# A change to a kernel

A Trainium2 kernel in Tile. Each change is traced through the code before it is run; then its result is given, and at the end why.

## The inputs

From the reference program:

~~~python
D_MODEL = 1024
BATCH = 1
SEQ = 256
DEPTH = 2
HEAD_DIM = 64
EPS = 1e-6
SWA_Q_HEADS = 8
SWA_KV_HEADS = 2
SWA_GROUP = SWA_Q_HEADS // SWA_KV_HEADS
WINDOW = 128
BLOCK = 128
SWA_WIDTH = SWA_Q_HEADS * HEAD_DIM
KV_WIDTH = SWA_KV_HEADS * HEAD_DIM
SSM_WIDTH = D_MODEL // 2
SSM_GROUP_CH = 16
SSM_GROUPS = SSM_WIDTH // SSM_GROUP_CH
SSM_STATE = 64
DT_MIN = 0.001
DT_MAX = 0.1
EVEN_IN = SWA_WIDTH + 2 * KV_WIDTH + SSM_WIDTH
EVEN_MIX = SWA_WIDTH + SSM_WIDTH
SB_HEADS = D_MODEL // HEAD_DIM
SB_WIDTH = SB_HEADS * HEAD_DIM
SB_BLOCK = 128
D_FF = -(-8 * D_MODEL // (3 * 256)) * 256
N_EVEN = (DEPTH + 1) // 2
N_ODD = DEPTH // 2
DEPTH_2 = 1
M_HEADS = 4
M_HEAD_DIM = 128
M_WIDTH = M_HEADS * M_HEAD_DIM
CONV_W = 4
CHUNK = 128
A_HEADS = 8
A_HEAD_DIM = 64
A_WIDTH = A_HEADS * A_HEAD_DIM
DIL_PATTERNS = ((128, 1), (512, 4), (2048, 16))
N_BUCKETS = 32
MAX_DISTANCE = 2048
MIX_WIDTH = M_WIDTH + A_WIDTH
IN_COLS = 3 * M_WIDTH + 2 * M_HEADS + 3 * A_WIDTH
PEER_HEADS = 8
def setup_inputs(seed=0):
    out = dict(first_inputs(seed))
    for name, value in second_inputs(seed + 1).items():
        if name != "x":
            out[name + "_2"] = value
    return out
def setup_inputs(seed=0):
    import zlib
    import numpy as np
    out = dict(_drawn_inputs(seed))
    spreads = {}
    factors = {'even_norm': 7.186,
     'q_norm': 8.0,
     'k_norm': 8.0,
     'sinks': 4.777,
     'ssm_a_re': 8.0,
     'ssm_b_re': 3.072,
     'ssm_b_im': 3.118,
     'ssm_c_re': 3.052,
     'ssm_c_im': 3.043,
     'ssm_b_glu': 8.0,
     'odd_norm': 4.078,
     'norm1_g_2': 4.67,
     'conv_b_2': 6.433,
     'ig_b_2': 200.0,
     'mh_norm_g_2': 8.0,
     'skip_m_2': 8.0,
     'qn_g_2': 8.0,
     'kn_g_2': 8.0,
     'norm2_g_2': 8.0,
     'w_query_2': 5.814,
     'sub_keys1_2': 5.986,
     'sub_keys2_2': 5.9,
     'expert_u_2': 6.449,
     'expert_v_2': 5.792}
    for name, (base, spread) in spreads.items():
        noise = np.random.default_rng([zlib.crc32(name.encode()), seed]).standard_normal(out[name].shape)
        drawn = base * np.exp(spread * noise) if base else spread * noise
        out[name] = __import__('jax').numpy.asarray(drawn.astype(out[name].dtype))
    for name, factor in factors.items():
        out[name] = (out[name] * factor).astype(out[name].dtype)
    return out
~~~

## The kernel

This version passes the check below. Parts that the changes do not touch are left out, as marked.

~~~python
import math
from contextlib import ExitStack
import numpy as np
import concourse.bass as bass
import concourse.tile as tile
from concourse import mybir
from concourse._compat import with_exitstack
F32 = mybir.dt.float32
F32R = mybir.dt.float32r
BF16 = mybir.dt.bfloat16
I32 = mybir.dt.int32
U32 = mybir.dt.uint32
AF = mybir.ActivationFunctionType
OP = mybir.AluOpType
# ... lines 15 to 45 left out
def tile_kernel(ctx: ExitStack, tc: tile.TileContext, x, w, eu, ev, pp, cst, rows, ifb, wif, bias, wqk, subk, out, stage=99, dbg=None):
# ... lines 47 to 49 left out
    V = nc.vector
# ... lines 51 to 55 left out
    def cp(o, i):
        return A.activation(o, i, AF.Copy)
    def tt(o, a, b, op, e=None):
        return (e or V).tensor_tensor(o, a, b, op=op)
    def mul(o, a, b, e=None):
        return tt(o, a, b, OP.mult, e)
    def add(o, a, b, e=None):
        return tt(o, a, b, OP.add, e)
    def sub(o, a, b, e=None):
        return tt(o, a, b, OP.subtract, e)
# ... lines 66 to 68 left out
        return (e or V).tensor_scalar(o, a, s1, s2, op0=op0, op1=op1)
    def stt(o, a, s, b, op0, op1, **k):
        return V.scalar_tensor_tensor(o, a, s, b, op0=op0, op1=op1, **k)
    consts = ctx.enter_context(tc.tile_pool(name="consts", bufs=1))
    acts = ctx.enter_context(tc.tile_pool(name="acts", bufs=1))
    ring = ctx.enter_context(tc.tile_pool(name="ring", bufs=1))
    dram = ctx.enter_context(tc.tile_pool(name="dram", bufs=1, space=DRAM))
    psum = ctx.enter_context(tc.tile_pool(name="psum", bufs=1, space=PSUM))
    def bank(name="mm", bufs=4):
        return psum.tile([128, 512], F32, name=name, tag=name, bufs=bufs)
    class Stream:
        def __init__(self, ap, pool, nraw, tag, nh):
            self.ap, self.pool, self.nraw, self.tag, self.nh = ap, pool, nraw, tag, nh
            self.i = 0
            self.ahead = []
        def prefetch(self, into=None):
            self.ahead.append(self.load(into))
        def next(self):
            return self.ahead.pop(0) if self.ahead else self.load()
        def load(self, into=None):
            r = self.pool.tile([128, 1024], F32, name="raw", tag="raw", bufs=self.nraw)
            S.dma_start(r, self.ap[self.i])
            self.i += 1
            hi, lo = into or (ring.tile([128, 1024], F32R, name=n_, tag=n_, bufs=self.nh) for n_ in ("whi", "wlo"))
            cp(hi, r)
            self.last = sub(lo, r, hi.bitcast(F32))
            return hi, lo
    def split(hi, lo, src, eng_hi="a"):
        if eng_hi == "a":
            cp(hi, src)
        else:
            V.tensor_copy(hi, src)
        sub(lo, src, hi.bitcast(F32))
# ... lines 102 to 150 left out
    def transpose4(srcs, tag="mm"):
        p = bank(tag)
        for i, s_ in enumerate(srcs):
            T.transpose(p[:, i * 128:(i + 1) * 128], s_, ident)
        return p
    def prep(gain, kind, acc=None, chunks=(), bufs=(), table=None):
# ... lines 157 to 159 left out
        half = lambda i: slice(i * 512, (i + 1) * 512)
# ... lines 161 to 165 left out
        def parts(j, hf):
            return [(k, slice(j * 128, (j + 1) * 128), pb[j, hf][:, k % 4 * 128:(k % 4 + 1) * 128]) for k in range(4 * hf, 4 * hf + 4)]
# ... lines 168 to 176 left out
        def chunk_mm(j, hf, i):
            sl = slice(j * 128, (j + 1) * 128)
# ... lines 179 to 184 left out
        def xs(u):
            for j in range(2):
                sl = slice(j * 128, (j + 1) * 128)
# ... lines 188 to 216 left out
        else:
            while len(W.ahead) < n:
# ... lines 219 to 271 left out
    def rows_of(r, at=None, e=G):
# ... lines 273 to 281 left out
        cp(rb, p[:, 0:256])
# ... lines 283 to 293 left out
    def xs_block(n=512, tag="mm", hook=None, ps=None):
        per = 1024 // n
        for u in range(2 if ps else 0, 8 // per):
# ... lines 297 to 300 left out
            for kk in range(per):
                k = u * per + kk
                for j in range(2):
                    sl = slice(j * 128, (j + 1) * 128)
# ... lines 305 to 313 left out
    def out_chunks(acc, os, first, last):
        ws = [W.next() for _ in os]
        for j in range(2):
            sl = slice(j * 128, (j + 1) * 128)
            for i, (oh, ol) in enumerate(os):
                hi, lo = ws[i]
                for hf in range(2):
                    c = slice(hf * 512, (hf + 1) * 512)
# ... lines 322 to 325 left out
    def even_layer(_):
        es = ExitStack()
        sb = es.enter_context(tc.tile_pool(name="sb", bufs=1))
        at = st = sb
# ... lines 330 to 344 left out
        def exp_f32(o, x_):
            ni = st.tile([128, 16], I32, name="eni", tag="eni")
            nf, r_, q_ = (st.tile([128, 16], F32, name=n_, tag=n_) for n_ in ("enf", "er", "eq"))
# ... lines 348 to 350 left out
            V.tensor_copy(nf, ni)
            stt(r_, nf, -0.693359375, r_, OP.mult, OP.add)
            stt(r_, nf, 0.693359375 - math.log(2.0), r_, OP.mult, OP.add)
            ts(sc_, nf, 8388608.0, 127.0 * 8388608.0, OP.mult, OP.add)
            ts(q_, r_, 1.0 / math.factorial(9), None, OP.mult)
            for i_ in range(8, 0, -1):
                stt(q_, q_, 1.0 / math.factorial(i_), r_, OP.add, OP.mult)
# ... lines 358 to 382 left out
        def cmul(orr, oii, ar_, ai_, br_, bi_, shape, e=None):
# ... lines 384 to 396 left out
            sub(orr, t1, t2, e)
# ... lines 398 to 424 left out
        sub(t2, t2, t3)
# ... lines 426 to 430 left out
        for m in (2, 3):
# ... lines 432 to 434 left out
            pu.append(p)
# ... lines 436 to 449 left out
        with tc.issue_after(last_dg[0].ins):
# ... lines 451 to 460 left out
            while n < 64:
# ... lines 462 to 486 left out
        def outer(outs, j0, terms, tags, e):
            bj = lambda t: t[:, :, j0:j0 + LC, None].to_broadcast([128, 16, LC, 16])
            bm = lambda t: t[:, :, None, :].to_broadcast([128, 16, LC, 16])
            for i, (p1_, m1_, p2_, m2_, op) in enumerate(terms):
# ... lines 491 to 493 left out
                elif tags == "wk":
# ... lines 495 to 500 left out
                for h in range(2):
                    hs = slice(h * 64, (h + 1) * 64)
                    tt(outs[i][hs, :, :, h, :], q1[hs], q2[hs], op, e)
# ... lines 504 to 506 left out
        for h in range(2):
            hs = slice(h * 64, (h + 1) * 64)
            G.tensor_copy(cbd[hs, 0, :, h], c_re[hs])
            G.tensor_copy(cbd[hs, 1, :, h], cneg[hs])
        rho_t = sb.tile([128, 16, 64], F32, name="rho_t")
        cp(rho_t, rho[:, :, None].to_broadcast([128, 16, 64]))
# ... lines 513 to 530 left out
    def even_core(sb, r, qp, kvp, ssq, kn_g, sk, bcd, cbd, clr, clr0, clr1, u4, uP, ec, es_, rho_t, dbt):
# ... lines 532 to 539 left out
        at = [{}, {}]
# ... lines 541 to 558 left out
        def heads_T(j):
            js = slice(j * 128, (j + 1) * 128)
# ... lines 561 to 565 left out
            cp(kT[:, js], p[:, :128])
        def scores(j, b):
            n = 128 * (j + 1)
            js = slice(j * 128, (j + 1) * 128)
            per = 4 // (j + 1)
            pb = [bank("acc") for _ in range(2)]
            for a_ in range(2):
                rr = slice(a_ * 64, (a_ + 1) * 64)
# ... lines 574 to 578 left out
        def smax(j, b):
# ... lines 580 to 584 left out
            hs = slice(2 * per * b, 2 * per * (b + 1))
            mx, nm, e8 = (at[j][k][:, hs] for k in ("mx", "nm", "e8"))
            for a_ in range(2):
                V.tensor_reduce(mx[:, a_::2], pb[a_][:, 0:per * n].rearrange("p (i s) -> p i s", i=per), axis=AX.X, op=OP.max)
            stt(nm, mx, -1.0, nsk[:, hs], OP.mult, OP.min)
            add(e8, sk[:, hs], nm)
# ... lines 591 to 612 left out
        def probs_T(j, i):
            pt = sb.tile([128, 8, 128], F32, name="pt", tag="oq%d" % (2 + i))
            for q in range(2):
                p = transpose4([at[j]["sc"][:, 4 * q + k, i * 128:(i + 1) * 128] for k in range(4)], "acc")
                cp(pt[:, 4 * q:4 * q + 4], p.rearrange("p (h t) -> p h t", h=4))
# ... lines 618 to 624 left out
        def out_split(j):
            js = slice(j * 128, (j + 1) * 128)
            split(oh[:, :, js], ol[:, :, js], at[j]["po"].rearrange("p (c t) -> p c t", c=4))
        bct = [[sb.tile([128, 8, 128], F32, name="bct%d%d" % (i, q), tag="oq%d" % (2 * i + q)) for q in range(2)]
               for i in range(2)]
        def inputs_T(q):
            for i in range(2):
                p = transpose4([bcd[i][:, 4 * q + k].rearrange("p j h q -> p (j h q)") for k in range(4)])
                cp(bct[i][q // 2][:, 4 * (q % 2):4 * (q % 2) + 4, :], p.rearrange("p (s n) -> p s n", s=4))
# ... lines 634 to 642 left out
        def taps():
# ... lines 644 to 652 left out
            cp(tk[0], p.rearrange("p (m n) -> p m n", m=4))
        def taps_T():
            p = transpose4([tk[0][:, m] for m in range(4)])
            cp(kt, p.rearrange("p (s n) -> p s n", s=16))
        f2 = lambda t: t.rearrange("p s c -> p (s c)")
        hms = [None, None]
        def scan_ops(half):
            sr = slice(half * 8, half * 8 + 8)
# ... lines 661 to 671 left out
            return [
# ... lines 673 to 677 left out
                lambda: sub(g3, g3, g4),
# ... lines 679 to 683 left out
                lambda: tt(hm[:, 0, :, 1:64], v8(g1), v8(g3), OP.subtract),
                lambda: mul(g1, g2, esf),
                lambda: mul(g3, g4, ecf),
                lambda: tt(hm[:, 1, :, 1:64], v8(g1), v8(g3), OP.add),
            ]
        def run(ops):
            for f in ops:
# ... lines 691 to 711 left out
        def gelu(mp):
            m2 = slice(mp * 2, mp * 2 + 2)
            act(yg[:, m2], yT[:, m2], AF.Gelu_apprx_tanh)
            split(yh[:, m2], yl[:, m2], yg[:, m2])
# ... lines 716 to 773 left out
        acc = out_accum()
# ... lines 775 to 790 left out
        for m in range(4):
# ... lines 792 to 800 left out
            split(soh[:, m], sol[:, m], os_[:, m])
# ... lines 802 to 804 left out
    def ffn(nxt, gain, kind, table=None):
# ... lines 806 to 814 left out
        def gated_unit(pg, pu):
# ... lines 816 to 825 left out
            split(hh, hl, h)
            pend.append((hh, hl))
        for f in range(1, 22):
# ... lines 829 to 836 left out
            if f < 19 or f == 21:
                out_chunks(acc, [pend.pop(0)], f == 1, False)
        bufs = [tuple(sb.tile([128, 1024], F32R, name="%s%d" % (n_, i)) for n_ in ("nwh", "nwl")) for i in range(2)]
# ... lines 840 to 842 left out
    def odd_layer(nxt):
# ... lines 844 to 853 left out
        acc = out_accum()
        pend = None
        for c in range(9):
# ... lines 857 to 867 left out
            if pend is not None:
                cc = c - 1
                po = bank()
                for a in range(2):
                    hc = slice((2 * cc + a) * 64, (2 * cc + a + 1) * 64)
# ... lines 873 to 877 left out
                split(oh, ol, po[:, 0:256])
            if c < 8:
                zs = [bank(), bank()]
                for a in range(2):
                    r = slice(a * 64, (a + 1) * 64)
# ... lines 883 to 887 left out
            if c < 8:
                ws = []
                for a in range(2):
# ... lines 891 to 907 left out
                    ws.append(wt)
                cur = ws
            pend = cur if c < 8 else None
        bufs = [tuple(sb.tile([128, 1024], F32R, name="%s%d" % (n_, i)) for n_ in ("nwh", "nwl")) for i in range(2)]
# ... lines 912 to 914 left out
    def mix2(nxt):
# ... lines 916 to 947 left out
        at = [{}, {}]
# ... lines 949 to 955 left out
        def heads_T(j):
            for which, dst in ((0, aqT), (1, akT)):
                p = transpose4([at[j][which][:, 2 * i:2 * i + 2].rearrange("p a b -> p (a b)") for i in range(4)])
                cp(dst[:, :, j * 128:(j + 1) * 128], p.rearrange("p (c t) -> p c t", c=4))
        def scores(j, half):
# ... lines 961 to 965 left out
            hs = slice(4 * half, 4 * half + 4)
            for i in (2 * half, 2 * half + 1):
                for a in range(2):
                    p = bank("acc")
                    rr = slice(a * 64, (a + 1) * 64)
                    T.matmul(p[:, :n], aqT[rr, i, j * 128:(j + 1) * 128], akT[rr, i, :n], start=True, stop=True)
                    stt(sc[:, 2 * i + a], p[:, :n], 0.125, bias_t[:, 2 * i + a, 256 - n:], OP.mult, OP.add)
            V.tensor_reduce(nm[:, hs], sc[:, hs], axis=AX.X, op=OP.max, negate=True)
        def exps(j, half):
# ... lines 975 to 979 left out
            hs = slice(4 * half, 4 * half + 4)
            for h in range(4 * half, 4 * half + 4):
                act(sc[:, h], sc[:, h], AF.Exp, bias=nm[:, h:h + 1], accum_out=den[:, h:h + 1])
            V.reciprocal(rd[:, hs], den[:, hs])
# ... lines 984 to 986 left out
        def probs_T(j, i):
            pt = wk.tile([128, 8, 128], F32, name="pt", tag="nxn", bufs=2)
            for q in range(2):
                p = transpose4([at[j]["sc"][:, 4 * q + k, i * 128:(i + 1) * 128] for k in range(4)], "acc")
                cp(pt[:, 4 * q:4 * q + 4], p.rearrange("p (h t) -> p h t", h=4))
# ... lines 992 to 1001 left out
        def out_split(j):
            js = slice(j * 128, (j + 1) * 128)
            split(aoh[:, :, js], aol[:, :, js], at[j]["po"].rearrange("p (c t) -> p c t", c=4))
# ... lines 1005 to 1007 left out
        split(wih, wil, wif_r)
# ... lines 1009 to 1025 left out
        def silu(m):
            act(cT[:, m], cy.pop(m), AF.Silu, bias=cvt[:, 16 + m:17 + m])
# ... lines 1028 to 1032 left out
        def gates():
# ... lines 1034 to 1038 left out
            gp.append(p)
# ... lines 1040 to 1050 left out
        def gates_scan():
            stt(ls, fg, 0.0, ab, OP.min, OP.subtract)
            V.tensor_tensor_scan(bcum, reset, ls, 0.0, op0=OP.mult, op1=OP.add)
            sub(ra, ig, bcum)
# ... lines 1055 to 1063 left out
        def gates_col():
            p = bank("acc")
            for i, s_ in enumerate((ra[:, 0:128], ra[:, 128:256], em[:, 0:128], em[:, 128:256], iw, w0)):
                T.transpose(p[:, i * 4:(i + 1) * 4], s_, ident[:4, :4])
# ... lines 1068 to 1072 left out
        def qk(h):
# ... lines 1074 to 1076 left out
            cp(qT[:, h], p[:, 0:256])
# ... lines 1078 to 1092 left out
        def state():
            for hp in range(2):
# ... lines 1095 to 1098 left out
                cp(cst1[:, 2 * hp:2 * hp + 2], p[:, 0:258].rearrange("p (h d) -> p h d", h=2))
        def decay(c):
            t0 = slice(c * 128, (c + 1) * 128)
# ... lines 1102 to 1114 left out
        def chunk(c):
            t0 = slice(c * 128, (c + 1) * 128)
            D = ch[c]["D"]
            ht = sb.tile([128, 4, 129], F32, name="ht", tag="ht", bufs=2)
            for hp in range(2):
# ... lines 1120 to 1124 left out
                if c == 0:
                    cp(ht[:, 2 * hp:2 * hp + 2], p3)
# ... lines 1127 to 1135 left out
        def chunk_norm(c):
# ... lines 1137 to 1141 left out
            tt(dn, dn, col[:, 2 + c], OP.max)
# ... lines 1143 to 1169 left out
        def gated_T(c):
            hn = ch[c]["hn"]
            t0 = slice(c * 128, (c + 1) * 128)
            p = transpose4([hn[:, h * 128:(h + 1) * 128] for h in range(4)])
            split(yh_[:, :, t0], yl_[:, :, t0], p.rearrange("p (c t) -> p c t", c=4))
# ... lines 1175 to 1181 left out
        with tc.manual_schedule(engines={mybir.EngineType.PE, mybir.EngineType.DVE, mybir.EngineType.Activation}):
# ... lines 1183 to 1187 left out
            kp = xs_block(512, "acc", hooks((), (F(lambda: rbs.append(rows_of(r))),)))
# ... lines 1189 to 1198 left out
            p2 = conv_mm()
            silu(1)
            gates()
            heads_T(0)
            heads(1)
            conv(2, p2)
# ... lines 1205 to 1208 left out
            ps = xs_block(512, "mm", hooks((F(silu, 3), F(A.preload_act_table_set, "natural_log_exp_and_others"), F(gates_ev), F(scores, 0, 0)),
# ... lines 1210 to 1214 left out
            ps = xs_block(512, "mm", hooks((F(qk, 0), F(qk, 1), F(gates_col), F(scaled, 0, 1)), (F(qk, 2), F(qk, 3), F(exps, 1, 0)),
# ... lines 1216 to 1219 left out
            ps = xs_block(512, "mm", hooks((F(state), F(decay, 1), F(scaled, 1, 1)), (F(chunk, 0), F(probs_T, 0, 0), F(chunk_norm, 0)),
# ... lines 1221 to 1245 left out
        bufs = [tuple(sb.tile([128, 1024], F32R, name="%s%d" % (n_, i)) for n_ in ("nwh", "nwl")) for i in range(2)]
        nxt = prep("norm2", "ws", acc, [(yh_[:, k], yl_[:, k]) for k in range(1, 4)], bufs)
        es.close()
        return nxt
    def finish_early():
        for j in range(2):
            S.dma_start(out[j * 128:(j + 1) * 128, :], xt[j])
    steps = [even_layer, lambda n: ffn(n, "odd_norm", "xs", "natural_log_exp_and_others"), odd_layer, lambda n: ffn(n, "norm1", "xs"), mix2]
    W_START = [0, 20, 86, 118, 184]
    only = dbg.get("only")
    V.memset(ones, 1.0)
    if only == 5:
        W.i = 216
        steps = []
    elif only is not None:
        W.i = W_START[only]
        nxt = None
        if only:
            nxt = prep(GAINS[only], "xs" if only in (2, 4) else "ws")
            late_consts()
        steps[only](nxt)
        finish_early()
        p1.close()
        return
    if only == 5:
        late_consts()
    nxt = None
    for i, f in enumerate(steps):
        nxt = f(nxt)
        if stage == i + 1:
            finish_early()
            p1.close()
            return
    if only == 5:
        nxt = prep("norm2", "ws")
    rc = consts.tile([128, 2], F32, name="rc")
    G.tensor_copy(rc, nxt[0])
    xd = dram.tile([256, 1024], F32, name="xd")
    for j in range(2):
        S.dma_start(xd[j * 128:(j + 1) * 128, :], xt[j])
    p1.close()
    p2 = ctx.enter_context(tc.tile_pool(name="p2", bufs=1))
    iota = C("iota")
    NB = 2
    EB = 128 // NB
    GS = [None] * NB
    GS[0] = p2.tile([128, EB, 256], F32, name="gs0", tag="gs0")
    g1 = ExitStack()
    p3 = g1.enter_context(tc.tile_pool(name="p3", bufs=1))
    scs = p3.tile([128, 4096], F32, name="scs")
    nh, nl = (p3.tile([128, 8, 256], F32R, name=n_) for n_ in ("nh", "nl"))
    one_p = p3.tile([128, 128], F32, name="one_p")
    dg_p = p3.tile([128, 2, 128], F32, name="dg_p")
    rb_p = p3.tile([128, 256], F32, name="rb_p")
    nf = [p3.tile([128, 256], F32, name="nf%d" % i) for i in range(2)]
    G.memset(one_p, 1.0)
    subk_t = p3.tile([128, 16, 128], F32, name="subk_t")
    S.dma_start(subk_t, subk)
    pkT = p2.tile([128, 5, 256], BF16, name="pkT")
    iota4 = p2.tile([128, 128, 4], BF16, name="iota4")
    V.tensor_copy(iota4, iota[:, :, None].to_broadcast([128, 128, 4]))
    tv = p2.tile([128, 2, 16, 16], F32, name="tv", tag="gb", bufs=2)
    ti = p2.tile([128, 2, 16, 16], U32, name="ti", tag="gb", bufs=2)
    def q_step(m):
        if m < 2:
            p = nxt[1][m]
        else:
            hi, lo = W.next()
            ahead()
            p = bank()
            mm_ws(p[:, :256], hi, lo, 0, 8, xh, xl)
        qT = p3.tile([128, 256], F32, name="pqT", tag="pqT", bufs=5)
        cp(qT, p[:, :256])
        return qT
    def s_step(m, qT):
        p = bank()
        for j in range(2):
            T.matmul(p[:, j * 128:(j + 1) * 128], qT[:, j * 128:(j + 1) * 128], subk_t[:, m], start=True, stop=True)
        sc = scs[:, m * 256:(m + 1) * 256].rearrange("p (j k) -> p j k", j=2)
        for j in range(2):
            act(sc[:, j], p[:, j * 128:(j + 1) * 128], AF.Copy, scale=rc[:, j:j + 1])
# ... lines 1327 to 1345 stand in the diff
        V.tensor_copy(iF, ti[:, j])
        vc = p2.tile([128, 8, 16], F32, name="tvc", tag="tvc", bufs=1)
        ic = p2.tile([128, 8, 16], U32, name="tic", tag="tic", bufs=1)
        st_j[j] = dict(iF=iF, vc=vc, ic=ic)
    def top_b1(j, h):
        v = tv[:, j]
# ... lines 1352 to 1359 stand in the diff
        sub(gt, vc, vc[:, :, 0:1].to_broadcast([128, 8, 16]))
        act(gt, gt, AF.Exp)
        gs = p2.tile([128, 8], F32, name="gsum", tag="gsum", bufs=1)
        V.tensor_reduce(gs, gt, axis=AX.X, op=OP.add)
        V.reciprocal(gs, gs)
        mul(gt, gt, gs[:, :, None].to_broadcast([128, 8, 16]))
        st_j[j]["gt"] = gt
        st_j[j]["e12"] = p2.tile([128, 2, 8, 16], F32, name="e12", tag="e12", bufs=1)
        st_j[j]["qf"] = []
        for i in range(2):
            q = p2.tile([128, 8, 16], U32, name="tq", tag="tq", bufs=1)
            if i == 0:
                V.tensor_scalar(q, ic, 4, None, op0=OP.logical_shift_right)
            else:
                V.tensor_scalar(q, ic, 15, None, op0=OP.bitwise_and)
            qf = p2.tile([128, 8, 16], F32, name="tqf", tag="tqf%d" % i, bufs=1)
            V.tensor_copy(qf, q)
            st_j[j]["qf"].append(qf)
    def top_d0(j, i, h):
        d_ = st_j[j]
        oh = p2.tile([128, 16, 16], F32, name="toh", tag="cand", bufs=2)
        tt(oh, d_["qf"][i][:, h, :, None].to_broadcast([128, 16, 16]), iota[:, None, 0:16].to_broadcast([128, 16, 16]), OP.is_equal)
        mul(oh, oh, d_["iF"][:, 2 * h + i, None, :].to_broadcast([128, 16, 16]), G)
        d_["oh", i, h] = oh
    def top_d1(j, i, h):
        V.tensor_reduce(st_j[j]["e12"][:, i, h], st_j[j].pop(("oh", i, h)), axis=AX.X, op=OP.add)
    def top_e(j):
        d_ = st_j[j]
        p = bank("acc", 4)
        f = lambda t: t.rearrange("p h k -> p (h k)")
        for i, s_ in enumerate((f(d_["e12"][:, 0]), f(d_["e12"][:, 1]), f(d_["gt"]))):
# ... lines 1391 to 1397 stand in the diff
        sub(r[:, 1], r[:, 0], pkT[:, 3, js])
        V.tensor_copy(pkT[:, 4, js], r[:, 1])
    def u_step(e):
        hi, lo = UW.next()
        ahead()
        p = bank()
        mm_ws(p[:, :256], hi, lo, 0, 8, *((nh, nl) if e < EB else (xh, xl)))
        act(GS[e // EB][:, e % EB], p[:, :256], AF.Gelu)
    def gate_a(t0, b):
        a = p2.tile([128, 3, 2, EB, 4], BF16, name="ga", tag="ga", bufs=2)
        o = p2.tile([128, 2, 128, 4], BF16, name="gb", tag="gb", bufs=2)
        def tb(i, n):
            return pkT[:, i, t0:t0 + 8].rearrange("p (g t) -> p g t", g=2)[:, :, None, :].to_broadcast([128, 2, n, 4])
# ... lines 1411 to 1419 stand in the diff
        for i in range(8):
            for k in range(3):
                T.matmul(p[:, i * EB:(i + 1) * EB], o[:, i // 4, :, i % 4], a[:, k, i // 4, :, i % 4], start=k == 0, stop=k == 2)
        return p
    def gate_mul(t0, b, p):
        g = GS[b][:, :, t0:t0 + 8]
# ... lines 1426 to 1445 stand in the diff
    bg = []
    credit = [0.0]
    def run_bg(slack):
        credit[0] += slack
        while bg and credit[0] >= bg[0][0]:
            c_, f_ = bg.pop(0)
            credit[0] -= c_
            f_()
        if not bg:
            credit[0] = 0.0
    UW = Stream(eu, ring, 4, "u", 3)
    VW = Stream(ev, ring, 4, "u", 3)
    def ahead():
        for st_, n_ in ((W, NW), (UW, 128), (VW, 128)):
            if st_.i < n_:
                st_.prefetch()
                return
    vh = [None, None]
    def v_split(e):
        if e == 0:
            vh[:] = [acts.tile([128, 8, 256], F32R, name=n_, tag=t_) for n_, t_ in (("vh", "xh"), ("vl", "xl"))]
        split(vh[0][:, e % 8], vh[1][:, e % 8], GS[e // EB][:, e % EB])
    with tc.manual_schedule(engines={mybir.EngineType.PE, mybir.EngineType.DVE, mybir.EngineType.Activation}):
        qs = [q_step(m) for m in range(3)]
        for m in range(16):
            if m < 13:
                qs.append(q_step(m + 3))
# ... lines 1473 to 1492 stand in the diff
            for n_, x_ in enumerate(ih):
# ... lines 1494 to 1517 stand in the diff
            if e < 126:
                v_split(e + 2)
            ah, al = vh[0][:, e % 8], vh[1][:, e % 8]
            for j in range(2):
                sl = slice(j * 128, (j + 1) * 128)
# ... lines 1523 to 1529 stand in the diff
        for hf in range(2):
            c = slice(hf * 512, (hf + 1) * 512)
            add(xr[:, c], xr[:, c], acc[j][hf])
            S.dma_start(out[j * 128:(j + 1) * 128, c], xr[:, c])
def _xs(Wm, n=512):
    K, N = Wm.shape
    per = 1024 // n
    return (Wm.reshape(K // (128 * per), per, 128, N // n, n).transpose(3, 0, 2, 1, 4).reshape(-1, 128, 1024))
def _ws(Wm):
    K, M = Wm.shape
    return Wm.reshape(K // 128, 128, M // 128, 128).transpose(2, 1, 0, 3).reshape(M // 128, 128, K)
def _rows(Wm):
    return Wm.reshape(-1, 128, 1024)
def _bucket(d):
    n = np.maximum(d, 1).astype(np.float32)
    large = 16 + (np.log(n / np.float32(16)) / np.float32(np.log(2048 / 16)) * np.float32(16)).astype(np.int32)
    return np.where(d < 16, np.maximum(d, 0), np.minimum(large, 31))
def _consts():
    c = np.zeros((128, NCC), np.float32)
    def put(n, v):
        c[:v.shape[0], CC[n][0]:CC[n][1]] = v
    i, j = np.arange(128)[:, None], np.arange(128)[None, :]
    s = np.arange(256)[None, :]
    d = 128 + i - s
    put("ident", np.eye(128, dtype=np.float32))
    put("swa", np.where((d >= 0) & (d < 128), 0.0, NEG))
    mult = ((d >= 0) & (d <= 128)).astype(np.float64) + ((d >= 0) & (d % 4 == 0)) + ((d >= 0) & (d % 16 == 0))
    put("lnm", np.log(np.maximum(mult, 1)))
    put("negtri", np.where(i >= j, -1.0, 0.0))
    put("mstrict", np.where(i < j, 0.0, NEG))
    put("mincl", np.where(i <= j, 0.0, NEG))
    put("hmask", (i // 16 % 2 == np.arange(2)[None, :]).astype(np.float32))
    put("negone", np.full((128, 128), -1.0))
    put("iota", np.broadcast_to(j, (128, 128)))
    e4 = np.zeros((4, 4, 128), np.float32)
    for h in range(4):
        e4[h, h] = 1
    put("exp4", e4.reshape(4, 512))
    r = np.ones((4, 256), np.float32)
    r[:, [0, 128]] = 0
    put("reset", r)
    return c
def pack(I):
    I = {k: np.asarray(v) for k, v in I.items()}
    g = lambda n: I[n][0]
    cat = np.concatenate
    hp = [h for i in range(4) for h in (i, i + 4)]
    win = g("even_w_in")
    wq = win[:, :512].reshape(1024, 8, 64)[:, hp].reshape(1024, 512)
    wo = g("even_w_out")
    wo_a = wo[:512].reshape(8, 64, 1024)[hp].reshape(512, 1024)
    glu = g("ssm_w_glu").reshape(4, 128, 2, 2, 128).transpose(2, 1, 3, 0, 4).reshape(2, 128, 1024)
    def ffn(L):
        a, b, c = _ws(I["ffn_w_gate"][L]), _ws(I["ffn_w_up"][L]), _rows(I["ffn_w_down"][L])
        u = []
        for f in range(22):
            u += [a[f], b[f]]
            if 1 <= f < 19:
                u.append(c[f - 1])
        return u + list(c[18:])
    od = g("odd_w_in")
    oq, ok, ov = _ws(od[:, :1024]), _ws(od[:, 1024:2048]), _xs(od[:, 2048:])
    oo = _rows(g("odd_w_out"))
    odd = list(ov)
    for c in range(9):
        if c < 8:
            odd += [ok[c], oq[c]]
        if c:
            odd.append(oo[c - 1])
    w2 = g("w_in_2")
    o = w2[:, 0:512], w2[:, 512:1024], w2[:, 1024:1536], w2[:, 1536:1544], w2[:, 1544:2056], w2[:, 2056:2568], w2[:, 2568:3080]
    wo2 = _rows(g("w_out_2"))
    units = (list(_ws(win[:, 768:])) + list(_xs(wq)) + list(_xs(win[:, 512:768], 256))
             + list(_rows(wo_a)) + list(glu) + list(_rows(wo[512:]))
             + ffn(0) + odd + ffn(1)
             + list(_xs(o[4])) + list(_xs(o[5])) + list(_ws(o[0])) + list(_xs(o[1])) + list(_xs(o[6])) + list(_xs(o[2]))
             + list(wo2[4:]) + list(wo2[:4]) + list(_ws(g("w_query_2"))))
    w = np.ascontiguousarray(np.stack(units))
    assert w.shape == (NW, 128, 1024), w.shape
    eu = np.ascontiguousarray(g("expert_u_2").reshape(128, 128, 8, 128).transpose(0, 3, 2, 1)).reshape(128, 128, 1024)
# ... lines 1610 to 1643 left out
def kernel(**inputs):
# ... lines 1645 to 1649 left out
    for name in ORDER:
        a = packed[name]
        arrays[f"in_{name}_dram"] = a
        args.append(nc.dram_tensor(f"in_{name}_dram", a.shape, mybir.dt.from_np(a.dtype), kind="ExternalInput").ap())
# ... lines 1654 to 1658 left out
~~~

## The check

Each version is built for the chip and then run in the instruction-level simulator with its race detector on. The run must end, and the outputs must be finite and agree with the reference within bounds. A version can fail by a data race, a semaphore race, a deadlock, NaN or inf, wrong values, a read of memory that it has not written, or a refusal by the build. The simulator fills memory that was never written with NaN and refuses most reads of bytes that still belong to an earlier tile. Tile gives a tile its slot at its first write; tiles of one tag take their slots in the order in which the code first writes them, while other ready work may be reordered; a deadlock over slots is found when the kernel is built. The race detector takes semaphore waits and drains, with what follows from them, as order. Queue order serves between TensorE's matmuls and transposes, except in the row-tile case below; on another engine it does not order a compute instruction's write after an earlier compute instruction's read, whatever the distance. It also counts as data races, when nothing orders them, two engines on one PSUM bank and 32-partition quadrant, reads included; two matmuls from different row tiles of one tiling mode into one bank and quadrant; and two Pool instructions in which different Q7 cores both read or both write the same 16 partitions, the cores being counted from each operand's start partition. A wait on an engine's compute instruction covers its earlier compute instructions. Most reads of SBUF or PSUM bytes last written under another tensor's name are refused, padding included.

## Change 1, to the kernel above

~~~diff
--- before.py
+++ after.py
@@ -1327,19 +1327,22 @@
         if "s" in dbg:
             for j in range(2):
                 S.dma_start(dbg["s"][j * 128:(j + 1) * 128, m], sc[:, j])
-    def norm_step(k):
+    def norm_a(k):
         f = nf[k % 2]
         add(f, xh[:, k].bitcast(F32), xl[:, k].bitcast(F32))
         mul(f, f, rb_p)
-        split(nh[:, k], nl[:, k], f)
+        cp(nh[:, k], f)
+    def norm_b(k):
+        sub(nl[:, k], nf[k % 2], nh[:, k].bitcast(F32))
     def top16(v_, i_, s_):
-        V.max(v_[:, 0:8], s_)
-        V.max_index(i_[:, 0:8], v_[:, 0:8], s_)
-        V.match_replace(s_, v_[:, 0:8], s_, -3.0e38)
-        V.max(v_[:, 8:16], s_)
-        V.max_index(i_[:, 8:16], v_[:, 8:16], s_)
-    def top_a(m, j):
-        top16(tv[:, j, m], ti[:, j, m], scs[:, m * 256 + j * 128:m * 256 + (j + 1) * 128])
+        return [lambda: V.max(v_[:, 0:8], s_),
+                lambda: V.max_index(i_[:, 0:8], v_[:, 0:8], s_),
+                lambda: V.match_replace(s_, v_[:, 0:8], s_, -3.0e38),
+                lambda: V.max(v_[:, 8:16], s_),
+                lambda: V.max_index(i_[:, 8:16], v_[:, 8:16], s_)]
+    def top_a(m):
+        ops = [top16(tv[:, j, m], ti[:, j, m], scs[:, m * 256 + j * 128:m * 256 + (j + 1) * 128]) for j in range(2)]
+        bg.extend((0.21, f) for pair in zip(*ops) for f in pair)
     st_j = {}
     def top_b0(j):
         iF = p2.tile([128, 16, 16], F32, name="tiF", tag="tiF", bufs=1)
@@ -1352,8 +1355,9 @@
         cand = p2.tile([128, 16, 16], F32, name="cand", tag="cand", bufs=2)
         add(cand, v[:, 2 * h, :, None].to_broadcast([128, 16, 16]), v[:, 2 * h + 1, None, :].to_broadcast([128, 16, 16]), G)
         st_j[j]["cand", h] = cand
-    def top_b2(j, h):
-        top16(st_j[j]["vc"][:, h], st_j[j]["ic"][:, h], st_j[j].pop(("cand", h)).rearrange("p a b -> p (a b)"))
+    def top_b2(j, hs):
+        ops = [top16(st_j[j]["vc"][:, h], st_j[j]["ic"][:, h], st_j[j].pop(("cand", h)).rearrange("p a b -> p (a b)")) for h in hs]
+        return [(0.34, f) for pair in zip(*ops) for f in pair]
     def top_c(j):
         vc, ic = st_j[j]["vc"], st_j[j]["ic"]
         gt = p2.tile([128, 8, 16], F32, name="gt", tag="gt", bufs=1)
@@ -1391,7 +1395,7 @@
             T.transpose(p[:, i * 128:(i + 1) * 128], s_, ident)
         js = slice(j * 128, (j + 1) * 128)
         V.tensor_copy(pkT[:, 0:2, js], p[:, 0:256].rearrange("p (a t) -> p a t", a=2))
-        r = p2.tile([128, 2, 128], F32, name="gres", tag="cand", bufs=2)
+        r = p2.tile([128, 2, 128], F32, name="gres")
         cp(pkT[:, 2, js], p[:, 256:384])
         sub(r[:, 0], p[:, 256:384], pkT[:, 2, js])
         V.tensor_copy(pkT[:, 3, js], r[:, 0])
@@ -1411,9 +1415,9 @@
         def ib(c, n):
             return iota4[:, c:c + n, :][:, None].to_broadcast([128, 2, n, 4])
         tt(a[:, 2], ib(b * EB, EB), tb(0, EB), OP.is_equal)
+        tt(o, ib(0, 128), tb(1, 128), OP.is_equal)
         for i in range(3):
             mul(a[:, i], a[:, 2], tb(2 + i, EB))
-        tt(o, ib(0, 128), tb(1, 128), OP.is_equal)
         return a, o
     def gate_mm(a, o, pool):
         p = bank(*pool)
@@ -1426,20 +1430,20 @@
         mul(g, g, p[:, 0:8 * EB].rearrange("p (t e) -> p e t", t=8))
     class Gates:
         def __init__(self, b, pool):
-            self.b, self.pool, self.n, self.a, self.p = b, pool, 0, None, None
+            self.b, self.pool, self.n, self.made, self.a, self.p = b, pool, 0, 0, [], []
+        def prime(self):
+            if self.made < 32:
+                self.a.append(gate_a(8 * self.made, self.b))
+                self.made += 1
+        def weigh(self):
+            n, p = self.p.pop(0)
+            gate_mul(8 * n, self.b, p)
         def step(self):
-            b, n = self.b, self.n
-            if n == 0:
-                self.a = gate_a(0, b)
-            p = gate_mm(*self.a, self.pool)
-            if n < 31:
-                self.a = gate_a(8 * (n + 1), b)
-            if n:
-                gate_mul(8 * (n - 1), b, self.p)
-            if n == 31:
-                gate_mul(8 * n, b, p)
-            self.p = p
+            self.p.append((self.n, gate_mm(*self.a.pop(0), self.pool)))
             self.n += 1
+            self.prime()
+            while len(self.p) > (1 if self.n < 32 else 0):
+                self.weigh()
         def until(self, share):
             while self.n < min(32, math.ceil(32 * share)):
                 self.step()
@@ -1473,20 +1477,26 @@
             if m == 1:
                 rows_of(rc, (one_p, dg_p, rb_p))
             s_step(m, qs.pop(0))
-            bg += [(1.05, lambda m=m, j=j: top_a(m, j)) for j in range(2)]
+            if m:
+                top_a(m - 1)
+            if 4 <= m < 12:
+                norm_b(m - 4)
             if 3 <= m < 11:
-                norm_step(m - 3)
-            if m >= 1:
-                run_bg(1.2)
+                norm_a(m - 3)
+            run_bg(1.2)
+        top_a(15)
         for k in range(8):
             G.tensor_copy(xh[:, k], nh[:, k])
             G.tensor_copy(xl[:, k], nl[:, k])
+        gates = [Gates(0, ("acc", 4)), Gates(1, ("mm", 4))]
+        u = [0]
+        due = []
         for j in range(2):
-            bg.append((0.2, lambda j=j: (top_b0(j), top_b1(j, 0))))
-            for h in range(8):
-                if h < 7:
-                    bg.append((0.0, lambda j=j, h=h: top_b1(j, h + 1)))
-                bg.append((1.7, lambda j=j, h=h: top_b2(j, h)))
+            bg.append((0.2, lambda j=j: top_b0(j)))
+            bg.append((0.0, lambda j=j: (top_b1(j, 0), top_b1(j, 1))))
+            for h in range(0, 8, 2):
+                bg.append((0.0, lambda j=j, h=h: bg.__setitem__(slice(0, 0), top_b2(j, (h, h + 1))
+                                                                + ([(0.0, lambda: (top_b1(j, h + 2), top_b1(j, h + 3)))] if h < 6 else []))))
             bg.append((1.0, lambda j=j: top_c(j)))
             ih = [(i, h) for i in range(2) for h in range(8)]
             bg.append((0.35, lambda j=j: top_d0(j, 0, 0)))
@@ -1494,24 +1504,32 @@
                 if n_ < 15:
                     bg.append((0.35, lambda j=j, y_=ih[n_ + 1]: top_d0(j, *y_)))
                 bg.append((0.35, lambda j=j, x_=x_: top_d1(j, *x_)))
-            bg.append((0.3, lambda j=j: top_e(j)))
+            bg.append((0.0, lambda j=j: due.append((u[0] + 2, j))))
         lead = EB + 14
-        gates = Gates(0, ("acc", 4))
         for e in range(128):
+            u[0] = e
             if e == EB:
                 g1.close()
                 p4 = ctx.enter_context(tc.tile_pool(name="p4", bufs=1))
                 GS[1] = p4.tile([128, EB, 256], F32, name="gs1")
             u_step(e)
-            if e < lead:
-                run_bg(1.35 if e < lead - 1 else 1e9)
-            else:
-                gates.until((e - lead + 1) / (124 - lead))
-        gates = Gates(1, ("mm", 4))
-        gates.step()
+            if due and due[0][0] == e:
+                top_e(due.pop(0)[1])
+            if e < lead - 3:
+                run_bg(1.35)
+            elif e == lead - 3:
+                run_bg(1e9)
+            elif e == lead:
+                gates[0].prime()
+            elif e > lead:
+                gates[0].until((e - lead) / (124 - lead))
+        gates[1].prime()
+        gates[1].prime()
         acc = out_accum()
         v_split(0)
+        gates[1].step()
         v_split(1)
+        gates[1].step()
         for e in range(128):
             hi, lo = VW.next()
             ahead()
@@ -1523,7 +1541,7 @@
                 for hf in range(2):
                     c = slice(hf * 512, (hf + 1) * 512)
                     mm_xs(acc[j][hf], ah[:, sl], al[:, sl], hi[:, c], lo[:, c], e == 0, e == 127)
-            gates.until((e + 1) / 60)
+            gates[1].until((e + 1) / 60)
     for j in range(2):
         xr = ring.tile([128, 1024], F32, name="xr", tag="raw", bufs=4)
         S.dma_start(xr, xd[j * 128:(j + 1) * 128, :])
~~~

### Trace

1. Hunks in order.
   - `norm_step` becomes `norm_a` and `norm_b` (`nf`, `nh`, `nl`). `top16` returns five lambdas, and `top_a(m)` puts both j on `bg`, interleaved.
   - `top_b2(j, hs)` returns interleaved lambdas for two `cand` tiles.
   - `gres` leaves tag `cand` for its own tag in `p2`.
   - `gate_a` writes `o` before the three `mul` calls.
   - `Gates` gets queues `a` and `p`, with `prime` and `weigh` (tags `ga`, `gb`, banks `acc` or `mm`).
   - The m loop delays `top_a` and `norm_b` by one trip. The `bg` list is rebuilt, and `top_e` moves to a `due` list.
   - The u loop primes and steps `gates[0]`. `gates[1]` is primed twice, then stepped between the v_splits and in the e loop.

2. Norm halves. Trip m=3 runs `norm_a(0)`. m=4 runs `norm_b(0)` on `nf[0]`, then `norm_a(1)` on `nf[1]`. m=10 ends with `norm_a(7)`, m=11 with `norm_b(7)`. Could `nf[0]` be overwritten before `norm_b(0)` reads it? Its next writer is `norm_a(2)` at m=5, traced later. `rb_p` is written at m=1. All eight blocks of `nh` and `nl` exist before the Pool copies into `xh`/`xl`, and `q_step(15)`, the last reader of the old `xh`/`xl`, is emitted at m=12. The tile dependencies cover the Pool copies against both sides.

3. `top16` closures. Each call binds its own `v_, i_, s_`, and `(0.21, f)` stores the function object, so no late binding arises. `zip` gives max(j0), max(j1), max_index(j0), and so on; each stream keeps max, max_index, match_replace, max, max_index. Does interleaving break a value-load/find pair? Each `max_index` and `match_replace` call receives its match values as an operand, `v_[:, 0:8]` or `v_[:, 8:16]`, so nothing is carried between calls. `top_a(m - 1)` at trip m comes after `s_step(m - 1)` wrote its `scs` columns; `top_a(15)` follows the loop.

4. `cand` slots, bufs=2. `(top_b1(j, 0), top_b1(j, 1))` fills two. The next item calls `top_b2(j, (0, 1))`, which pops both and inserts ten lambdas at the head of `bg`, followed by the item tracing `top_b1` for h=2 and 3. `run_bg` has already popped its own item before calling `f_()`, so the insertion lands in front of the next block. The inner lambda takes j and h from the outer defaults. Thus both slots have all their readers traced before tiles 2 and 3 are written. h=6 inserts nothing further. Could `toh` need a third slot? The order is d0(0), d0(1), d1(0), d0(2), d1(1): two live at most, and the last two are released before j=1's `cand`.

5. `due` schedule. Suspicion: two entries with the same e would let only one `top_e` run, leaving part of `pkT` unwritten. `top_a` costs 16·10·0.21 = 33.6. Each j costs 0.2 + 4·10·0.34 + 1.0 + 32·0.35 = 26.0. The m loop supplies 15 useful slacks of 1.2 = 18, as m=0 resets the credit. The backlog is 15.6. j=0 completes after about 41.6/1.35, near e=30, hence due near 32. j=1 completes after 67.6/1.35, near e=50, due near 52. Both precede lead-3 = 75, so the entries are apart and each equality is met, since the check for e precedes `run_bg` and the stamp is e+2.

6. Single-slot tiles under the delayed `top_e(0)`. It reads `e12` and `gt` of j=0, both bufs=1. Could `top_c(1)` claim them first, with DVE in fixed order? `top_c(1)` stands behind 0.2 + 13.6 credits, ten u trips, whereas `top_e(0)` comes two trips later. `tiF`, `tvc`, `tic` and `tqf` of j=0 were last read by the d and c items already traced. No cycle over slots forms. The `e12` and `gt` entries stored in `st_j[0]` still name live tiles.

7. `gres`. Two instances share one slot, used near e=32 and 52; the second first write waits on the first's reads. Its columns `r[:, 0]` and `r[:, 1]` are each written before being read. Space grows by 2·128·4 = 1024 bytes. In bytes, `p2`: 65536 + 2560 + 1024 + 4096 + 1024 + 512 + 512 + 2048 + 512 + 32 + 1024 + 512 + 1024 + 6144 + 1024 = 87584. `gs1` adds 65536, and the ring (raw 4, whi and wlo 3 each) 40960. `xh`/`xl` add 16384, total 210464 before consts, against about 208 KiB from the Trainium skill's SBUF page (224 KiB less 16 KiB). The left-out consts decide the remaining bytes, about 2,400; most may live in `p1`, closed earlier. The printed lines show no overflow, yet this margin is thin.

8. `gates[0]`. Trip e=78 primes block 0: its `gb` tile takes a slot of `tv`/`ti`, whose readers `top_b0` and `top_b1` are all traced. At e=79 the share is 1/46, so one step: mm(0), n=1, prime block 1, nothing weighed. A middle step n does mm(n), gate_a(n+1), then weigh(n-1). At e=124 the share is 1: step 31 pushes p, n=32, no prime, and the while loop empties both entries. All 32 blocks of GS[0] get weighed once. GS[0] was complete at e=63, and `top_e` wrote `pkT` before.

9. `gates[1]`. Two primes fill both `ga` and `gb` slots. Step 0: mm(0) pops block 0, then prime makes block 2, reusing block 0's slot. DVE waits for PE's mm(0), already earlier in PE's order, and mm(0) needs only an `mm` bank. Is a bank cycle possible? At most n-1 and n are live, of four. At step 31 `made` is 32, so no prime, and both products drain. The until share reaches 1 at e=59; `v_split(64)`, the first `v_split` to read GS[1], is traced at e=62. `v_split(0)` and `(1)` read GS[0] only. GS[1] itself was filled by u steps 64 to 127.

10. PSUM. `top_e` uses `acc` while u steps use `mm`; `gates[0]` releases `acc` before the accumulators' first writes at e=0, and `gates[1]` uses `mm` after the u steps. `out_accum` is left out, but its call is not changed. The accumulation groups inside `gate_mm` still run one after another, so a `start` clears only bits of finished groups, the zero-region rule of the Trainium skill's PSUM page.

11. `gate_a` reorder. `o` depends on `iota4` and `pkT[:, 1]` only; `a[:, 2]` is still multiplied last, i=2, after serving as mask for i=0 and 1. Values are unchanged.

12. Weighing. The riskiest new access is `top_e`'s delayed read of the single-slot `e12` and `gt`, closed by `due.append((u[0] + 2, j))` against the credits ahead of `top_c(1)`. The `gres` kilobyte remains the residual doubt, a build refusal if consts are large. The forecast is that the version passes.

Verdict before the run: it passes the check (chance of passing: 86 in 100).

### Result

The version passed the check.

## Why change 1 passed

A near version deadlocked:

~~~text
DeadlockException: Deadlock detected!
Tile gres_10531 (needed by I-10533, InstTensorTensor from kernel.py::59) is waiting for a slot of tag 'cand' of pool 'p2' (bufs=2); all of that tag's slots are held by cand_10454, cand_10456.
Tile raw_10692 (needed by I-10693, InstDMACopy from kernel.py::90) is waiting for a slot of tag 'raw' (without tag= or offset=, a tile's tag is its name) of pool 'ring' (bufs=4); all of that tag's slots are held by raw_10541, raw_10581, raw_10617, raw_10657.
If the tiles on a line above must be live at the same time, raise bufs= for their tag or give some of them another tag.
  line 1673, in kernel: with tile.TileContext(nc) as tc:
~~~

From that version to this one:

~~~diff
--- before.py
+++ after.py
@@ -1396,5 +1396,5 @@
         js = slice(j * 128, (j + 1) * 128)
         V.tensor_copy(pkT[:, 0:2, js], p[:, 0:256].rearrange("p (a t) -> p a t", a=2))
-        r = p2.tile([128, 2, 128], F32, name="gres", tag="cand", bufs=2)
+        r = p2.tile([128, 2, 128], F32, name="gres")
         cp(pkT[:, 2, js], p[:, 256:384])
         sub(r[:, 0], p[:, 256:384], pkT[:, 2, js])
~~~

The riskiest place is the late `top_e(0)`. Entry `due.append((u[0] + 2, j))` holds it back while `bg` goes on to j=1. The pair `top_b1(j, 0), top_b1(j, 1)` costs 0.0, so both `cand` slots are taken within those trips. Releasing them needs 0.2 for `top_b0` plus ten lambdas at 0.34, 3.6 credits; the two `run_bg` calls between give at most 2.7. So `top_e(0)` is traced while readers of both tiles still lie ahead in the order that `manual_schedule` fixes for DVE.

In the near version `gres` asked for `tag="cand", bufs=2`. Its first write, the DVE `sub(r[:, 0], ...)`, waited for a slot whose last readers come later on the same DVE: a cycle. The message says so: `gres_10531` waits, slots held by `cand_10454` and `cand_10456`; the `raw` line is likely a consequence. Here `name="gres"` without a tag gives the tile its own slot, whose second use waits only on the first `top_e`. In the kernel before, `top_e` stood in `bg` behind every `top_b2` and `top_d1` of its j, and before the next `top_b1`, so sharing was safe.

The deciding rule, that a slot is freed only after its tile's last access (here a read), is inferred from the message, which names the tiles that hold the slots.

On a chip. No chip run of this version is shown, and a pass in the simulator leaves that open.

The trace in hindsight. Steps 5 and 6 found the risky interval, and step 12 rightly put the delayed `top_e` first, but for `e12` and `gt`. Step 7 gave `gres` its own slot yet took the retagging as a space cost; no step asked what sharing `cand` would do. Step 8 is off by one trip: at e=123 the share is 45/46, and `math.ceil(32 * share)` is already 32, so step 31 runs there and e=124 adds no step; every block is still weighed once. Steps 7 and 10 lean on left-out constants and `out_accum`; the pass settles the doubt over the last 2,400 or so bytes for the build.

To carry over. When a helper is moved later in a fixed DVE order, list each tile it first writes and check that its tag's slots are not held by tiles whose remaining readers are now traced after it.
